# A change to a kernel

A Trainium2 kernel in Tile. Each change is traced through the code before it is run; then its result is given, and at the end why.

## The inputs

From the reference program:

~~~python
D_MODEL = 1024
BATCH = 1
SEQ = 1024
DEPTH = 1
DEC_BATCH = 1
DEC_SEQ = 32
PAST_LEN = 512
CHUNK = 64
D_MIX = D_MODEL
D_CONV = D_MIX // 2
D_RET = D_MIX - D_CONV
N_RET_HEADS = 4
HEAD_DIM = D_RET // N_RET_HEADS
CONV_WIDTH = 31
D_FF = 2816
ROPE_THETA = 10000.0
EPS = 1e-6
D_IN = 2 * D_CONV + 4 * D_RET
kernel_name = "hybrid_conformer_retention_stream_step"
_first_inputs = setup_inputs
_narrow_inputs = setup_inputs
~~~

The reference program's inputs, by name, type and shape:

~~~text
x_prompt: float32 [1, 1024, 1024]
x_sample: float32 [1, 32, 1024]
state_conv: float32 [1, 1, 30, 512]
state_ret: float32 [1, 1, 4, 128, 128]
ffn1_norm_pre: float32 [1, 1024]
ffn1_w_gate: float32 [1, 1024, 2816]
ffn1_w_up: float32 [1, 1024, 2816]
ffn1_w_down: float32 [1, 2816, 1024]
ffn1_norm_post: float32 [1, 1024]
mix_norm_pre: float32 [1, 1024]
w_in: float32 [1, 1024, 3072]
conv_w: float32 [1, 31, 512]
conv_b: float32 [1, 512]
conv_ln_g: float32 [1, 512]
conv_ln_b: float32 [1, 512]
ret_gn_g: float32 [1, 512]
w_out: float32 [1, 1024, 1024]
mix_norm_post: float32 [1, 1024]
ffn2_norm_pre: float32 [1, 1024]
ffn2_w_gate: float32 [1, 1024, 2816]
ffn2_w_up: float32 [1, 1024, 2816]
ffn2_w_down: float32 [1, 2816, 1024]
ffn2_norm_post: float32 [1, 1024]
~~~

## The kernel

This version passes the check below.

~~~python
import heapq
from contextlib import ExitStack
import numpy as np
import concourse.bass as bass
import concourse.tile as tile
from concourse import mybir
from concourse._compat import with_exitstack
F32 = mybir.dt.float32
F32R = mybir.dt.float32r
AF = mybir.ActivationFunctionType
ALU = mybir.AluOpType
P = 128
D = 1024
KD = D // P
FF = 2816
NF = FF // P
NP = NF // 2
TS = 32
TP = 1024
T = TS + TP
PAST = 512
Q = 264
HT = 2 * Q
GAP = 30
NCV = 4
CW = 31
H = 4
EPS = 1e-6
GAMMA = [1.0 - 2.0 ** (-5 - h) for h in range(H)]
NG, GW = 6, 88
RCH = [[(0, TS), (32, 124), (156, 124), (280, 124), (404, 124)],
       [(0, 106), (106, 106), (212, 106), (318, 105), (423, 105)]]
DBLK = [(0, 1), (1, 2), (3, 2), (5, 2), (7, 4)]
VEC = {}
_o = 0
for _n, _w in (("f1pre", 8), ("f1post", 8), ("mpre", 8), ("mpost", 8), ("f2pre", 8), ("f2post", 8),
               ("cw", NCV * CW), ("cb", NCV), ("lg", NCV), ("lb", NCV), ("gn", H), ("zc", H), ("ex", H)):
    VEC[_n] = _o
    _o += _w
NVEC = _o
WBUFS = 7
FBUFS = 4
TAP_STEP = 1.0
RET_DELAY = (4.0, 10.0, 4.0, 4.0)
NORM_DELAY = (2.0, 3.0)
BEGIN_DELAY = 2.0
SPILL_STEP = (1.4, 2.8, 5.6, 9.0)
POST_STEP = 3.0
NEXT_DELAY = (16.0, 3.0)
MM_US = 0.124
@with_exitstack
def layer_kernel(ctx: ExitStack, tc: tile.TileContext, a: dict, o: dict):
    nc = tc.nc
    PS = bass.MemoryType.PSUM
    cst = ctx.enter_context(tc.tile_pool(name="cst", bufs=1))
    tp = ctx.enter_context(tc.tile_pool(name="tp", bufs=8))
    wp = ctx.enter_context(tc.tile_pool(name="wp", bufs=WBUFS))
    fp = ctx.enter_context(tc.tile_pool(name="fp", bufs=FBUFS))
    sml = ctx.enter_context(tc.tile_pool(name="sml", bufs=2))
    psm = ctx.enter_context(tc.tile_pool(name="psm", bufs=1, space=PS))
    pss = ctx.enter_context(tc.tile_pool(name="pss", bufs=2, space=PS))
    drm = ctx.enter_context(tc.tile_pool(name="drm", bufs=1, space=bass.MemoryType.DRAM))
    vec = cst.tile([P, NVEC], F32, name="vec")
    idn = cst.tile([P, P], F32, name="idn")
    one = cst.tile([P, P], F32, name="one")
    msk = cst.tile([P, P], F32, name="msk")
    mhalf = cst.tile([P, 8], F32, name="mhalf")
    uid = [0]
    def nm(s):
        uid[0] += 1
        return f"{s}_{uid[0]}"
    now = [0.0]
    pend = []
    def at(t, fn):
        uid[0] += 1
        heapq.heappush(pend, (t, uid[0], fn))
    def later(dt, fn):
        at(now[0] + dt, fn)
    def advance(dt):
        now[0] += dt
        while pend and pend[0][0] <= now[0]:
            heapq.heappop(pend)[2]()
    def held(ins):
        if last_mm:
            tc.add_manual_dep(ins.ins, last_mm[0], mybir.DependencyInfo(
                mybir.DependencyClass.NoSync, mybir.DependencyReason.SCHED_ONLY), reason="load")
    def load(out, in_):
        held(nc.sync.dma_start(out=out, in_=in_))
    last_mm = []
    def step():
        t, _, fn = heapq.heappop(pend)
        now[0] = max(now[0], t)
        fn()
    def flush():
        while pend:
            step()
    def col(name, i):
        return vec[:, VEC[name] + i:VEC[name] + i + 1]
    def ftile(s):
        return fp.tile([P, 8, Q], F32, name=nm(s), tag="f")
    def gtile(s):
        return fp.tile([P, 8, Q], F32, name=nm(s), tag="g", bufs=2)
    def flat(x):
        return x.rearrange("p s c -> p (s c)")
    def stt(n, s, tag="st"):
        return pss.tile([P, 512], F32, name=nm(s), tag=tag)[:, :n]
    def split(x, n, dve):
        hi = wp.tile([P, 4 * P], F32R, name=nm("whi"), tag="wh")[:, :n]
        lo = wp.tile([P, 4 * P], F32R, name=nm("wlo"), tag="wl")[:, :n]
        nc.scalar.activation(hi, x[:, :n], AF.Copy)
        (nc.vector if dve else nc.gpsimd).tensor_tensor(lo, x[:, :n], hi, ALU.subtract)
        return hi, lo
    def raw():
        return wp.tile([P, 4 * P], F32, name=nm("raw"), tag="raw", bufs=5)
    def fetch(t, src, i, nk):
        nc.sync.dma_start(out=t.rearrange("p (k c) -> p k c", k=nk), in_=src[:, i])
    def prep(src, nk, kind, dve_lo):
        ws = []
        def seven():
            n = nk * P
            a11, a12, a21, a22, s2 = (raw()[:, :n] for _ in range(5))
            for t, i in ((a11, 0), (a21, 1), (a22, 2), (a12, 3)):
                fetch(t, src, i, nk)
            yield
            s1 = wp.tile([P, 4 * P], F32, name=nm("s1"), tag="s1", bufs=1)[:, :n]
            v = nc.vector
            v.tensor_tensor(s1, a21, a22, ALU.add)
            v.tensor_tensor(s2, s1, a11, ALU.subtract)
            v.tensor_tensor(a21, a11, a21, ALU.subtract)
            yield
            for p, x in enumerate((a11, s1, a12, s2, a12, a22, a21)):
                if p == 4:
                    v.tensor_tensor(a12, a12, s2, ALU.subtract)
                ws.append(split(x, n, p in dve_lo))
                yield
        def paired():
            n = nk * P
            r = [raw() for _ in range(4)]
            a11, s1, a12, s2, s4, a22, s3 = (r[p // 2][:, p % 2 * n:p % 2 * n + n] for p in range(7))
            for t, i in ((a11, 0), (s3, 1), (a22, 2), (a12, 3)):
                fetch(t, src, i, nk)
            yield
            v = nc.vector
            v.tensor_tensor(s1, s3, a22, ALU.add)
            v.tensor_tensor(s2, s1, a11, ALU.subtract)
            v.tensor_tensor(s4, a12, s2, ALU.subtract)
            v.tensor_tensor(s3, a11, s3, ALU.subtract)
            yield
            for p in range(4):
                m = n if p == 3 else 2 * n
                hi, lo = split(r[p], m, p in dve_lo)
                ws.extend((hi[:, o:o + n], lo[:, o:o + n]) for o in range(0, m, n))
                yield
        def plain():
            n = nk * P
            t = [raw()[:, :n] for _ in range(4)]
            for x, i in zip(t, (0, 3, 1, 2)):
                fetch(x, src, i, nk)
            yield
            yield
            for p, x in enumerate(t):
                ws.append(split(x, n, p in dve_lo))
                yield
        return ws, {"seven": seven, "paired": paired, "plain": plain}[kind]()
    PART = ((0, 0), (1, 0), (0, 1), (1, 1), (0, 2), (1, 3), (1, 2))
    def differences(b, d):
        v = nc.vector
        v.tensor_tensor(d[:, 0], b[:, 3], b[:, 0], ALU.subtract)
        v.tensor_tensor(d[:, 1], b[:, 2], d[:, 0], ALU.subtract)
        v.tensor_tensor(d[:, 2], b[:, 2], b[:, 3], ALU.subtract)
        v.tensor_tensor(d[:, 3], b[:, 1], d[:, 1], ALU.subtract)
    def ttiles():
        return [tp.tile([P, n, Q], F32R, name=nm(t), tag=t) for t, n in (("tah", 3), ("tal", 3), ("tbh", 4), ("tbl", 4))]
    def seven(t):
        return [(t[2 * a][:, i], t[2 * a + 1][:, i]) for a, i in PART]
    def tbuild(b, d, dst, j, kp):
        t = ttiles()
        nc.scalar.activation(t[0], b[:, 0:3], AF.Copy)
        nc.vector.tensor_tensor(t[1], b[:, 0:3], t[0], ALU.subtract)
        def rest():
            differences(b, d)
            nc.scalar.activation(t[2], d, AF.Copy)
            nc.vector.tensor_tensor(t[3], d, t[2], ALU.subtract)
            dst[j][kp] = seven(t)
        return t, rest
    def tplain(b, dst, j, kp):
        hi = tp.tile([P, 4, Q], F32R, name=nm("tbh"), tag="tbh")
        lo = tp.tile([P, 4, Q], F32R, name=nm("tbl"), tag="tbl")
        nc.scalar.activation(hi, b, AF.Copy)
        nc.vector.tensor_tensor(lo, b, hi, ALU.subtract)
        dst[j][kp] = four(hi, lo)
    def four(hi, lo):
        return [(hi[:, i], lo[:, i]) for i in (0, 3, 1, 2)]
    def pieces(f):
        return f[:, 0:4:3], f[:, 1:3]
    def bank(s, bufs):
        return psm.tile([P, 512], F32, name=nm(s), tag=s, bufs=bufs)[:, :Q]
    def ready(tj, nk):
        while len(tj) < nk or None in [tj.get(k) for k in range(nk)]:
            step()
    def visit_plain(ws, tj, nk, evict, after, between, early=False):
        blocks = [(m, s) for m in (0, 1) for s in (0, 1)]
        def part(m, s, k, ps):
            w = slice(k * P, (k + 1) * P)
            for i in (0, 1):
                (wh, wl), (xh, xl) = ws[2 * m + i], tj[k][2 * i + s]
                for n, (l, r) in enumerate(((wh, xh), (wh, xl), (wl, xh))):
                    mm = nc.tensor.matmul(ps, l[:, w], r, start=k == 0 and i == 0 and n == 0,
                                          stop=k == nk - 1 and i == 1 and n == 2)
            last_mm[:] = [mm.ins.name]
            advance(6 * MM_US)
        def out(m, s):
            return bank(*(("px", 2) if s == 0 else ("py", 1) if m else ("pz", 1)))
        if early:
            ps = {}
            for k in range(nk):
                while k not in tj:
                    step()
                for b in blocks:
                    if k == 0:
                        ps[b] = out(*b)
                    part(*b, k, ps[b])
                between()
            for b in blocks:
                evict(*b, ps[b])
        else:
            ready(tj, nk)
            for b in blocks:
                ps = out(*b)
                for k in range(nk):
                    part(*b, k, ps)
                between()
                evict(*b, ps)
        after()
    def visit(ws, tj, nk, dst, acc, after, between):
        ready(tj, nk)
        def first(to, ps):
            if acc:
                nc.vector.tensor_tensor(to, to, ps, ALU.add)
            else:
                nc.scalar.activation(to, ps, AF.Copy)
        def add(to, ps):
            nc.vector.tensor_tensor(to, to, ps, ALU.add)
        def product(p, ps, start):
            for k in range(nk):
                w = slice(k * P, (k + 1) * P)
                (wh, wl), (xh, xl) = ws[p], tj[k][p]
                for i, (l, r) in enumerate(((wh, xh), (wh, xl), (wl, xh))):
                    mm = nc.tensor.matmul(ps, l[:, w], r, start=start and k == 0 and i == 0,
                                          stop=k == nk - 1 and i == 2, skip_group_check=True)
                last_mm[:] = [mm.ins.name]
                advance(3 * MM_US)
            between()
        x = bank("px", 2)
        product(0, x, True)
        first(dst[0], x)
        z = bank("pz", 1)
        product(1, z, True)
        first(dst[3], z)
        y = bank("py", 1)
        product(2, y, True)
        add(dst[0], y)
        product(3, x, False)
        first(dst[1], x)
        product(4, z, False)
        add(dst[1], z)
        y = bank("py", 1)
        product(5, y, True)
        first(dst[2], y)
        product(6, x, False)
        add(dst[3], x)
        add(dst[2], x)
        after()
    program = []
    def unit(src, nk, visits, dve_lo=(), kind="seven"):
        program.append((src, nk, visits, dve_lo, kind))
    trickle = []
    def run():
        made = [prep(s, nk, kind, dl) for s, nk, _, dl, kind in program]
        made.append(([], iter(())))
        next(made[0][1])
        for _ in made[0][1]:
            pass
        next(made[1][1])
        for n, (src, nk, visits, _, kind) in enumerate(program):
            ws = made[n][0]
            nxt = made[n + 1][1]
            each = 4 if kind.startswith("plain") else 7
            total = each * len(visits)
            if n + 1 < len(program):
                nkind = program[n + 1][4]
                pieces_ = {"seven": 7, "paired": 4, "plain": 4}[nkind]
                if nkind == kind == "seven":
                    plan = [max(0, total - 8 - (total > 7) * 3)] + [total - 7 + i for i in range(7)]
                else:
                    plan = [0] + [total - 1 - (pieces_ - 1 - i) * max(1, min(2, (total - 1) // pieces_)) for i in range(pieces_)]
            else:
                plan = []
            count = [0]
            def between():
                i = count[0]
                count[0] += 1
                for _ in range(plan.count(i)):
                    next(nxt, None)
                while trickle and trickle[0][0] <= now[0]:
                    trickle.pop(0)[1]()
            for before, tj, dst, acc, after in visits:
                if before:
                    before()
                if kind == "plain":
                    visit_plain(ws, tj, nk, dst, after, between, acc)
                else:
                    visit(ws, tj, nk, dst(), acc, after, between)
            for _ in nxt:
                pass
            if n + 2 < len(program):
                next(made[n + 2][1])
            made[n] = None
    class Norm:
        def __init__(self, n):
            self.n, self.got = n, 0
        def add(self, x, dt=0.0):
            def first():
                sq = fp.tile([P, 4, Q], F32, name=nm("sq"), tag="sq", bufs=1)
                nc.scalar.activation(sq, x, AF.Square)
                a, b = sq[:, 0:4:2], sq[:, 1:4:2]
                if self.got:
                    nc.vector.tensor_tensor(self.ss, self.ss, a, ALU.add)
                    nc.vector.tensor_tensor(self.ss, self.ss, b, ALU.add)
                else:
                    self.ss = fp.tile([P, 2, Q], F32, name=nm("ss"), tag="ss", bufs=2)
                    nc.vector.tensor_tensor(self.ss, a, b, ALU.add)
                self.got += 1
            if dt:
                later(dt, first)
            else:
                first()
        def finish(self, inv, mul, done, dt=NORM_DELAY):
            def first():
                assert self.got == self.n
                sp = stt(8, "sp")
                for g in range(NG):
                    s, c = divmod(g * GW, Q)
                    nc.tensor.matmul(sp[:GW, g:g + 1], self.ss[:, s, c:c + GW], one[:, 0:1], start=True, stop=True)
                v = sml.tile([P, 8], F32, name=nm("v"), tag="v")[:GW, :NG]
                r = sml.tile([P, 8], F32, name=nm("r"), tag="r")
                nc.vector.tensor_scalar(v, sp[:GW, :NG], inv / mul ** 2, EPS / mul ** 2, ALU.mult, ALU.add)
                nc.gpsimd.tensor_tensor(r[:GW, :NG], v, mhalf[:GW, :NG], ALU.pow)
                def second():
                    rb = self.ss
                    for s in range(2):
                        bc = stt(Q, "bc", "op")
                        for c in range(Q // GW):
                            g = s * (Q // GW) + c
                            nc.tensor.matmul(bc[:, c * GW:(c + 1) * GW], r[:GW, g:g + 1].to_broadcast([GW, P]), idn[:GW, :GW],
                                             start=True, stop=True)
                        nc.scalar.activation(rb[:, s], bc, AF.Copy)
                    done(rb)
                later(dt[1], second)
            later(dt[0], first)
    def half(j):
        return slice(j * HT, (j + 1) * HT)
    def two(x):
        return x.rearrange("p (s c) -> p s c", s=2)
    def groups(fs):
        return [f[:, 4 * i:4 * i + 4] for f in fs for i in (0, 1)]
    def pre_norm(j, bs, nrm, g, dst, also=None, plain=False, dt=NORM_DELAY, then=lambda: None):
        def done(rb):
            if also is not None:
                ex = [tp.tile([P, 4, Q], F32R, name=nm("ex"), tag=t) for t in ("tbh", "tbl")]
            rest = []
            for kp, b in enumerate(bs):
                for i, x in enumerate(pieces(b)):
                    nc.vector.scalar_tensor_tensor(x, x, col(g, 2 * kp + i), rb, ALU.mult, ALU.mult)
                if plain:
                    tplain(b, dst, j, kp)
                    continue
                if kp % 2 == 0:
                    d = gtile("df")
                t, r = tbuild(b, d[:, 4 * (kp % 2):4 * (kp % 2) + 4], dst, j, kp)
                if also is not None:
                    hi, lo = (x[:, kp] for x in ex)
                    nc.scalar.activation(hi, b[:, 3], AF.Copy)
                    nc.vector.tensor_tensor(lo, b[:, 3], hi, ALU.subtract)
                    r11, r21, r22 = ((t[0][:, i], t[1][:, i]) for i in range(3))
                    also[j][kp] = [r11, (hi, lo), r21, r22]
                    rest.append(r)
                else:
                    r()
            for r in rest:
                r()
            then()
        nrm.finish(1.0 / D, 1.0, done, dt)
    def residual(j, res):
        xs = []
        for k in range(KD):
            t = "tah" if k % 2 else "tal"
            xs.append(tp.tile([P, 3, Q], F32, name=nm("xs"), tag=t)[:, 0:2])
            load(flat(xs[k]), res[k, :, half(j)])
        return xs
    def post_norm(j, fs, nrm, xs, g, mul, out, gpre, dst, also=None, plain=False):
        def done(rb):
            n2 = Norm(4)
            for kp, b in enumerate(groups(fs)):
                for k, y in zip((2 * kp, 2 * kp + 1), pieces(b)):
                    nc.vector.scalar_tensor_tensor(y, y, col(g, k), rb, ALU.mult, ALU.mult)
                    nc.vector.tensor_tensor(y, y, xs[k], ALU.add)
                    nc.sync.dma_start(out=two(out[k, :, half(j)]), in_=y)
                if gpre is not None:
                    n2.add(b, POST_STEP * (kp + 1))
            if gpre is not None:
                pre_norm(j, groups(fs), n2, gpre, dst, also if j == 0 else None, plain, NEXT_DELAY)
        nrm.finish(1.0 / D, mul, done)
    def ffn(xt, wgu, wdn, res, gpost, out, gpre, nxt, lead, first):
        hth = drm.tile([NP, 2, P, 7, Q], F32, name=nm("hth"))
        htl = drm.tile([NP, 2, P, 7, Q], F32, name=nm("htl"))
        hb = {}
        def up_unit(fp_, j):
            def gate_dst():
                f = hb[fp_, j] = ftile("h")
                return [f[:, i] for i in (0, 3, 1, 2)]
            def gate_after():
                f = hb[fp_, j]
                nc.scalar.activation(f[:, 0:4], f[:, 0:4], AF.Silu)
            def up_dst():
                f = hb[fp_, j]
                return [f[:, i] for i in (4, 7, 5, 6)]
            def up_after():
                f = hb[fp_, j]
                nc.vector.tensor_tensor(f[:, 0:4], f[:, 0:4], f[:, 4:8], ALU.mult)
                spill()
            def spill():
                f = hb.pop((fp_, j))
                raw4 = fp_ >= DBLK[-1][0]
                hi = fp.tile([P, 8, Q], F32R, name=nm("hh"), tag="g", bufs=2)
                lo = fp.tile([P, 8, Q], F32R, name=nm("hl"), tag="g", bufs=2)
                def part(a, b, o):
                    nc.scalar.activation(hi[:, a:b], f[:, a + o:b + o], AF.Copy)
                    nc.vector.tensor_tensor(lo[:, a:b], f[:, a + o:b + o], hi[:, a:b], ALU.subtract)
                def store():
                    n = 4 if raw4 else 7
                    nc.sync.dma_start(out=hth[fp_, j, :, :n], in_=hi[:, :n].bitcast(F32))
                    nc.sync.dma_start(out=htl[fp_, j, :, :n], in_=lo[:, :n].bitcast(F32))
                if raw4:
                    later(SPILL_STEP[0], lambda: part(0, 4, 0))
                    later(SPILL_STEP[2], store)
                    return
                later(SPILL_STEP[0], lambda: part(0, 3, 0))
                later(SPILL_STEP[1], lambda: differences(f[:, 0:4], f[:, 4:8]))
                later(SPILL_STEP[2], lambda: part(3, 7, 1))
                later(SPILL_STEP[3], store)
            def place(m, s):
                return hb[fp_, j][:, ((0, 3), (1, 2))[m][s]]
            def gate_before():
                hb[fp_, j] = ftile("h")
            def gate_evict(m, s, ps):
                nc.scalar.activation(place(m, s), ps, AF.Silu)
            def up_evict(m, s, ps):
                nc.vector.tensor_tensor(place(m, s), place(m, s), ps, ALU.mult)
            if j == 0 and fp_ < lead:
                return (gate_before, first[j], gate_evict, fp_ == 0, lambda: None), (None, first[j], up_evict, False, spill)
            return (None, xt[j], gate_dst, False, gate_after), (None, xt[j], up_dst, False, up_after)
        for j in (0, 1):
            for f in range(lead):
                for i in (0, 1):
                    unit(wgu[f, i], 4, [up_unit(f, j)[i]], () if j == 0 else (4,), "seven" if j else "plain")
        for f in range(lead, NP):
            vs = [up_unit(f, j) for j in (0, 1)]
            for i in (0, 1):
                v0, v1 = vs[0][i], vs[1][i]
                if f == NP - 1 and i == 1:
                    v1 = (lambda: build(0, 2, 8.0, 0.0), *v1[1:])
                unit(wgu[f, i], 4, [v0, v1])
        ys = [[], []]
        sums = [None, None]
        xs = [None, None]
        def alloc():
            for j in (0, 1):
                ys[j] += [ftile("ys"), ftile("ys")]
        hts = [[{}, {}] for _ in DBLK]
        def load_t(b, j, k):
            kp = DBLK[b][0] + k
            if b == len(DBLK) - 1:
                t = [tp.tile([P, 4, Q], F32R, name=nm(x), tag=x) for x in ("tbh", "tbl")]
                hts[b][j][k] = four(*t)
                parts = [(t[0], hth, slice(0, 4)), (t[1], htl, slice(0, 4))]
            else:
                t = ttiles()
                hts[b][j][k] = seven(t)
                parts = list(zip(t, (hth, htl, hth, htl), (slice(0, 3), slice(0, 3), slice(3, 7), slice(3, 7))))
            return [lambda x=x, n=n, src=src: load(x.bitcast(F32), src[kp, j, :, n]) for x, src, n in parts]
        def build(b, free, us, wait):
            nk = DBLK[b][1]
            todo = [(j, k) for j in (0, 1) for k in range(nk)]
            n = min(free, len(todo))
            for i, (j, k) in enumerate(todo):
                t = now[0] + (us / n * i if i < n else wait)
                parts = 2 if b == len(DBLK) - 1 else 4
                for q in range(parts):
                    def one(q=q, j=j, k=k):
                        if q == 0:
                            got[b, j, k] = load_t(b, j, k)
                        got[b, j, k][q]()
                    trickle.append((t + (us / n / parts * q if i < n else 0.0), one))
        got = {}
        for b, (k0, nk) in enumerate(DBLK):
            last = b == len(DBLK) - 1
            def dn_visit(m, j, before, b=b, last=last):
                def block(i, s):
                    return ys[j][m // 2][:, 4 * (m % 2) + ((0, 3), (1, 2))[i][s]]
                def dst():
                    return [block(i, s) for i in (0, 1) for s in (0, 1)]
                def evict(i, s, ps):
                    nc.vector.tensor_tensor(block(i, s), block(i, s), ps, ALU.add)
                def after():
                    if last:
                        if m == 0:
                            sums[j] = Norm(4)
                            xs[j] = residual(j, res)
                        sums[j].add(ys[j][m // 2][:, 4 * (m % 2):4 * (m % 2) + 4])
                        if m == 3:
                            post_norm(j, ys[j], sums[j], xs[j], gpost, 0.5, out, gpre, nxt, None, True)
                return (before, hts[b][j], evict if last else dst, not last and b > 0, after)
            def start(b=b, nk=nk):
                if b == 0:
                    alloc()
                if b + 1 < len(DBLK):
                    us = 21 * nk * MM_US
                    build(b + 1, 8 - 2 * nk, max(5 * us, 16.0), 7 * us)
            src = [wdn[m, :, :, k0:k0 + nk] for m in range(4)]
            if last:
                for j in (0, 1):
                    for m in range(4):
                        unit(src[m], nk, [dn_visit(m, j, None)], (), "plain")
            else:
                for m in range(4):
                    unit(src[m], nk, [dn_visit(m, j, start if m == j == 0 else None) for j in (0, 1)], (), "paired")
    def mixer(xt, wt):
        cd = drm.tile([NCV, P, T], F32, name="cd")
        rd = drm.tile([H, P, T], F32, name="rd")
        sd = drm.tile([H, P, P], F32, name="sd")
        cf = {}
        hf = {}
        U0 = 4 * Q
        S = {}
        turn = {}
        def conv_unit(i, j):
            nu = HT + (CW - 1) * (2 - j)
            def before():
                f = cf[i, j] = ftile("cu")
                u = flat(f)[:, U0:U0 + nu]
                if j == 0:
                    load(u[:, 0:CW - 1], a["sconv"][:, i, :])
                    held(nc.gpsimd.memset(u[:, CW - 1 + TS:2 * (CW - 1) + TS], 0.0))
                else:
                    nc.gpsimd.tensor_copy(u[:, 0:CW - 1], cf[i])
            def evict(m, s, ps):
                f = cf[i, j]
                u = flat(f)[:, U0:U0 + nu]
                if m == 0:
                    nc.scalar.activation(f[:, s], ps, AF.Sigmoid)
                else:
                    o0 = (CW - 1) * (2 - j) + s * Q
                    c0 = TS if j == s == 0 else 0
                    nc.vector.tensor_tensor(u[:, o0 + c0:o0 + Q], f[:, s, c0:], ps[:, c0:], ALU.mult)
                    if c0:
                        nc.vector.tensor_tensor(u[:, CW - 1:CW - 1 + TS], f[:, s, :TS], ps[:, :TS], ALU.mult)
            def after():
                f = cf[i, j]
                x = flat(f)
                u = x[:, U0:U0 + nu]
                if j == 0:
                    nc.sync.dma_start(out=o["convs"][:, i, :], in_=u[:, TS:TS + CW - 1])
                    tl = sml.tile([P, CW - 1], F32, name=nm("tl"), tag=f"tl{i}", bufs=1)
                    nc.gpsimd.tensor_copy(tl, u[:, nu - (CW - 1):])
                    cf[i] = tl
                else:
                    nc.sync.dma_start(out=o["convp"][:, i, :], in_=u[:, nu - (CW - 1):])
                m = nu - (CW - 1)
                cc = x[:, 0:m]
                w = VEC["cw"] + i * CW
                taps.append((i, j, u, cc, m, w, 0))
                if len(taps) == 1:
                    at(now[0], lambda: tap(now[0]))
            return (before, xt[j], evict, False, after)
        taps = []
        def tap(t0):
            i, j, u, cc, m, w, t = taps[0]
            if t == 0:
                nc.vector.tensor_scalar(cc, u[:, 0:m], vec[:, w:w + 1], col("cb", i), ALU.mult, ALU.add)
            else:
                nc.vector.scalar_tensor_tensor(cc, u[:, t:t + m], vec[:, w + t:w + t + 1], cc, ALU.mult, ALU.add)
            if t + 1 < CW:
                taps[0] = (i, j, u, cc, m, w, t + 1)
            else:
                taps.pop(0)
                cf.pop((i, j))
                if j == 0:
                    nc.sync.dma_start(out=cd[i, :, 0:TS], in_=cc[:, 0:TS])
                    nc.sync.dma_start(out=cd[i, :, TS:HT], in_=cc[:, TS + GAP:])
                else:
                    nc.sync.dma_start(out=cd[i, :, half(1)], in_=cc)
                done.add(("c", i, j))
                go_on(j)
            if taps:
                at(t0 + TAP_STEP, lambda: tap(t0 + TAP_STEP))
        done = set()
        def go_on(j):
            if ("x", j) not in done:
                return
            if all(("c", i, j) in done for i in range(NCV)) and ("cn", j) not in done:
                done.add(("cn", j))
                jobs.append(lambda: conv_norm(j))
            if all(("r", h, j) in done for h in range(H)) and ("rb", j) not in done:
                done.add(("rb", j))
                jobs.append(lambda: ret_build(j))
            next_job()
        jobs, busy = [], []
        def next_job():
            if jobs and not busy:
                busy.append(1)
                later(0.5, jobs.pop(0))
        def job_done():
            busy.clear()
            next_job()
        def conv_norm(j):
            f = gtile("cn")
            bs = groups([f])
            cs = [x for b in bs for x in pieces(b)]
            for i in range(NCV):
                load(cs[i], two(cd[i, :, half(j)]))
            s = fp.tile([P, 2, Q], F32, name=nm("cs"), tag="ss", bufs=2)
            for i in range(1, NCV):
                nc.vector.tensor_tensor(s, s if i > 1 else cs[0], cs[i], ALU.add)
            def mean():
                for b in range(2):
                    mb = stt(Q, "mb", "op")
                    nc.tensor.matmul(mb, one, s[:, b], start=True, stop=True)
                    for i in range(NCV):
                        nc.vector.scalar_tensor_tensor(cs[i][:, b], mb, -1.0 / (NCV * P), cs[i][:, b], ALU.mult, ALU.add)
                n2 = Norm(2)
                n2.add(bs[0], 3.0)
                n2.add(bs[1], 4.5)
                n2.finish(1.0 / (NCV * P), 1.0, scale, (7.0, 3.0))
            def scale(rb):
                for i in range(NCV):
                    nc.vector.tensor_tensor(cs[i], cs[i], rb, ALU.mult)
                    nc.scalar.activation(cs[i], cs[i], AF.Silu, scale=col("lg", i), bias=col("lb", i))
                    if i % 2:
                        tplain(bs[i // 2], wt, j, i // 2)
                job_done()
            later(5.0, mean)
        def ret_build(j):
            f = gtile("rf")
            for h in range(H):
                load(pieces(f[:, 4 * (h // 2):4 * (h // 2) + 4])[h % 2], two(rd[h, :, half(j)]))
            for i in (0, 1):
                tplain(f[:, 4 * i:4 * i + 4], wt, j, 2 + i)
            job_done()
        def head_unit(h, j):
            def qk_before():
                hf[h, j] = ftile("hd")
                if h == 0:
                    for x, t in (("cos", "tah"), ("sin", "tal")):
                        hf[x] = tp.tile([P, 3, Q], F32, name=nm(x), tag=t)[:, 0:2]
                        load(hf[x], two(a[x][:, half(j)]))
                hf["sw"] = [tp.tile([P, 3, Q], F32, name=nm("sw"), tag=t)[:, 0:2] for t in ("tah", "tal")]
            def qk_evict(m, s, ps):
                sw = hf["sw"][m][:, s]
                nc.scalar.activation(sw[0:64], ps[64:128], AF.Copy)
                nc.scalar.activation(sw[64:128], ps[0:64], AF.Copy)
                nc.vector.tensor_tensor(hf[h, j][:, 2 * m + s], ps, hf["cos"][:, s], ALU.mult)
            def qk_after():
                f = hf[h, j]
                for m, sw in enumerate(hf["sw"]):
                    t = f[:, 2 * m:2 * m + 2]
                    nc.vector.tensor_tensor(sw, sw, hf["sin"], ALU.mult)
                    nc.vector.tensor_tensor(t, t, sw, ALU.add)
            def vg_evict(m, s, ps):
                nc.scalar.activation(hf[h, j][:, 4 + 2 * m + s], ps, AF.Silu if m else AF.Copy)
            def vg_after():
                f = hf[h, j]
                t = {x: flat(f[:, 2 * i:2 * i + 2]) for i, x in enumerate("qkvg")}
                for c, (r0, L) in enumerate(RCH[j]):
                    retain(h, j, c, r0, L, t)
            return (qk_before, xt[j], qk_evict, False, qk_after), (None, xt[j], vg_evict, False, vg_after)
        def retain(h, j, c, r0, L, t):
            smp = j == 0 and c == 0
            rt = RET_DELAY
            q, k, v = (t[x][:, r0:r0 + L] for x in "qkv")
            def first():
                kvs = stt(3 * P, "kvs")
                kp, vp, sp = kvs[:, 0:P], kvs[:, P:2 * P], kvs[:, 2 * P:2 * P + L]
                nc.tensor.transpose(kp[:L], k, idn)
                nc.tensor.transpose(vp[:L], v, idn)
                nc.tensor.matmul(sp[:L], k, q, start=True, stop=True)
                kt = sml.tile([P, P], F32, name=nm("kt"), tag="kt")
                nc.scalar.activation(kt[:L], kp[:L], AF.Copy, scale=float(GAMMA[h] ** L))
                vt = sml.tile([P, P], F32, name=nm("vt"), tag="vt")
                nc.scalar.activation(vt[:L], vp[:L], AF.Copy, scale=vec[:L, VEC["zc"] + h:VEC["zc"] + h + 1])
                sm = sml.tile([P, P], F32, name=nm("sm"), tag="sm")
                nc.vector.tensor_tensor(sm[:L, :L], sp[:L], msk[:L, :L], ALU.mult)
                later(rt[0], lambda: second(kt, vt, sm))
            def second(kt, vt, sm):
                if smp:
                    R = sml.tile([P, P], F32, name=nm("st0"), tag="S", bufs=3)
                    load(R, a["sret"][:, h, :])
                elif j == 1 and c == 0:
                    R = sml.tile([P, P], F32, name=nm("st1"), tag="S", bufs=3)
                    load(R, sd[h])
                else:
                    R = S.get(h)
                uo = stt(2 * P, "uo", "op")
                up, op = uo[:, 0:P], uo[:, P:2 * P]
                nc.tensor.matmul(up, kt[:L], vt[:L], start=True, stop=True)
                nc.tensor.matmul(op[:L], sm[:L, :L], vt[:L], start=True, stop=R is None)
                if R is not None:
                    nc.tensor.matmul(op[:L], q, R, start=False, stop=True)
                Sn = sml.tile([P, P], F32, name=nm("S"), tag="S", bufs=3)
                if R is None:
                    nc.scalar.activation(Sn, up, AF.Copy)
                else:
                    nc.vector.scalar_tensor_tensor(Sn, R, float(GAMMA[h] ** L), up, ALU.mult, ALU.add)
                if smp:
                    nc.sync.dma_start(out=o["rets"][:, h, :], in_=Sn)
                else:
                    S[h] = Sn
                    if r0 + L == HT:
                        nc.sync.dma_start(out=o["retp"][:, h, :] if j else sd[h], in_=Sn)
                bs = sml.tile([P, 6], F32, name=nm("bs"), tag="bs")
                mv = sml.tile([P, 2], F32, name=nm("mv"), tag="mv")
                nc.vector.bn_stats(bs[:L], op[:L])
                nc.vector.bn_aggr(mv[:L], bs[:L])
                rs = sml.tile([P, 2], F32, name=nm("rs"), tag="rs")
                nc.vector.tensor_scalar(rs[:L, 0:1], mv[:L, 1:2], vec[:L, VEC["ex"] + h:VEC["ex"] + h + 1], None, ALU.add)
                nc.gpsimd.tensor_tensor(rs[:L, 1:2], rs[:L, 0:1], mhalf[:L, 0:1], ALU.pow)
                on = sml.tile([P, P], F32, name=nm("on"), tag="on")
                nc.vector.tensor_scalar(on[:L], op[:L], mv[:L, 0:1], rs[:L, 1:2], ALU.subtract, ALU.mult)
                later(rt[1], lambda: third(on))
            def third(on):
                rp = stt(L, "rp")
                nc.tensor.transpose(rp, on[:L], idn[:L, :L])
                r = t["g"][:, r0:r0 + L]
                nc.vector.scalar_tensor_tensor(r, rp, col("gn", h), r, ALU.mult, ALU.mult)
                if c == len(RCH[j]) - 1:
                    nc.sync.dma_start(out=rd[h, :, half(j)], in_=t["g"])
                    hf.pop((h, j))
                    done.add(("r", h, j))
                    go_on(j)
            at = max(now[0] + rt[2], turn.get(h, 0.0))
            turn[h] = at + rt[3]
            later(at - now[0], first)
        def free(j):
            done.add(("x", j))
            go_on(j)
        return conv_unit, head_unit, free
    def out_proj(wt, res, gpost, out, gpre, nxt, also):
        ys = [[], []]
        sums = [None, None]
        xs = []
        def o_visit(m, j):
            def before():
                if m % 2 == 0:
                    ys[j].append(ftile("ys"))
            def evict(i, s, ps):
                nc.scalar.activation(ys[j][m // 2][:, 4 * (m % 2) + ((0, 3), (1, 2))[i][s]], ps, AF.Copy)
            def after():
                if m == 0:
                    sums[j] = Norm(4)
                    if j == 0:
                        xs[:] = [residual(0, res), residual(1, res)]
                sums[j].add(ys[j][m // 2][:, 4 * (m % 2):4 * (m % 2) + 4])
                if m == 3:
                    post_norm(j, ys[j], sums[j], xs[j], gpost, 1.0, out, gpre, nxt, also)
            return (before, wt[j], evict, False, after)
        for j in (0, 1):
            for m in range(4):
                unit(a["wo"][m], 4, [o_visit(m, j)], kind="plain")
    x1 = drm.tile([KD, P, T], F32, name="x1")
    x2 = drm.tile([KD, P, T], F32, name="x2")
    xt = [[{}, {}] for _ in range(4)]
    nc.sync.dma_start(out=vec, in_=a["vec"])
    nc.vector.memset(one, 1.0)
    nc.vector.memset(mhalf, -0.5)
    first = [[{}, {}], [{}, {}]]
    def fetch_x(j, q):
        f = ftile("x")
        for k in range(4):
            to = pieces(f[:, 4 * (k // 2):4 * (k // 2) + 4])[k % 2]
            nc.sync.dma_start(out=to, in_=two(a["x"][4 * q + k, :, half(j)]))
        return f
    inp = [[fetch_x(j, q) for q in (0, 1)] for j in (0, 1)]
    nc.sync.dma_start(out=idn, in_=a["idn"])
    nc.sync.dma_start(out=msk, in_=a["msk"])
    def begin(j):
        bs = groups(inp[j])
        nrm = Norm(4)
        for i, b in enumerate(bs):
            nrm.add(b, 0.0 if j == 0 else 2.0 * i)
        pre_norm(j, bs, nrm, "f1pre", xt[0], first[0] if j == 0 else None, False, (0.0, 0.0) if j == 0 else (10.0, 3.0),
                 (lambda: later(BEGIN_DELAY, lambda: begin(1))) if j == 0 else lambda: None)
    begin(0)
    ffn(xt[0], a["wgu1"], a["wd1"], a["x"], "f1post", x1, "mpre", xt[1], 3, first[0])
    conv, head, free = mixer(xt[1], xt[2])
    win = a["win"]
    def cu(i, j):
        unit(win[i], 4, [conv(i, j)], kind="plain")
    def hu(h, j):
        for i, v in enumerate(head(h, j)):
            unit(win[4 + 2 * h + i], 4, [v], kind="plain")
    for j in (0, 1):
        cu(0, j)
        cu(1, j)
        hu(0, j)
        cu(2, j)
        hu(1, j)
        cu(3, j)
        hu(2, j)
        hu(3, j)
        src, nk, ((b, tj, dst, acc, after),), dl, pl = program[-1]
        def then(after=after, j=j):
            after()
            free(j)
        program[-1] = (src, nk, [(b, tj, dst, acc, then)], dl, pl)
    out_proj(xt[2], x1, "mpost", x2, "f2pre", xt[3], first[1])
    ffn(xt[3], a["wgu2"], a["wd2"], x2, "f2post", o["y"], None, None, 3, first[1])
    run()
    flush()
def constants():
    half = P // 2
    pos = np.concatenate([np.arange(PAST, PAST + TS), np.arange(TP)]).astype(np.float32)
    inv = (np.float64(10000.0) ** (-np.arange(half) / half)).astype(np.float32)
    ang = (pos[None, :] * inv[:, None]).astype(np.float32).astype(np.float64)
    cos, sin = np.cos(ang), np.sin(ang)
    s = P ** -0.5
    g = np.array(GAMMA)
    i = np.arange(P)
    msk = i[None, :] >= i[:, None]
    zc = s * g[None, :] ** (-(i[:, None] + 1.0))
    ex = EPS * g[None, :] ** (-2.0 * (i[:, None] + 1.0))
    f = lambda v: np.ascontiguousarray(v, dtype=np.float32)
    return dict(
        cos=f(np.concatenate([cos, cos])), sin=f(np.concatenate([-sin, sin])),
        msk=f(msk), idn=f(np.eye(P)),
    ), f(np.concatenate([zc, ex], axis=1))
def kernel(**inputs):
    import concourse.bacc as bacc
    from concourse.bass_utils import run_bass_kernel_spmd
    w = {k: np.asarray(v) for k, v in inputs.items()}
    def blocks(m, pairs):
        t = m.reshape(m.shape[0] // P, P, m.shape[1] // P, P)
        return np.ascontiguousarray(np.stack([
            np.stack([t[0::2, :, c1], t[0::2, :, c2], t[1::2, :, c2], t[1::2, :, c1]], axis=0).transpose(2, 0, 1, 3)
            for c1, c2 in pairs]))
    def cols(v):
        return v.reshape(-1, P).T
    arrays, tails = constants()
    x = np.concatenate([w["x_sample"][0], w["x_prompt"][0]], axis=0)
    arrays["x"] = np.ascontiguousarray(x.T).reshape(KD, P, T)
    even = lambda n: [(2 * i, 2 * i + 1) for i in range(n // 2)]
    for i in ("1", "2"):
        arrays["wgu" + i] = np.stack([blocks(w[f"ffn{i}_w_gate"][0], even(NF)), blocks(w[f"ffn{i}_w_up"][0], even(NF))], axis=1)
        arrays["wd" + i] = blocks(w[f"ffn{i}_w_down"][0], even(KD))
    arrays["win"] = blocks(w["w_in"][0], [(4 + i, i) for i in range(NCV)] + [p for h in range(H) for p in ((8 + h, 12 + h), (16 + h, 20 + h))])
    arrays["wo"] = blocks(w["w_out"][0], even(KD))
    arrays["sconv"] = np.ascontiguousarray(w["state_conv"][0, 0].T.reshape(NCV, P, CW - 1).transpose(1, 0, 2))
    arrays["sret"] = np.ascontiguousarray(w["state_ret"][0, 0].transpose(1, 0, 2))
    arrays["vec"] = np.ascontiguousarray(np.concatenate(
        [cols(w[n][0]) for n in ("ffn1_norm_pre", "ffn1_norm_post", "mix_norm_pre", "mix_norm_post", "ffn2_norm_pre", "ffn2_norm_post")]
        + [w["conv_w"][0].T.reshape(NCV, P, CW).transpose(1, 0, 2).reshape(P, NCV * CW)]
        + [cols(w[n][0]) for n in ("conv_b", "conv_ln_g", "conv_ln_b", "ret_gn_g")] + [tails], axis=1))
    nc = bacc.Bacc("TRN2", target_bir_lowering=False, num_devices=1, dynamic_dma_scratch_size=1024)
    ins = {k: nc.dram_tensor("in_" + k, v.shape, mybir.dt.from_np(v.dtype), kind="ExternalInput").ap() for k, v in arrays.items()}
    shapes = {"y": (KD, P, T), "convp": (P, NCV, CW - 1), "convs": (P, NCV, CW - 1), "retp": (P, H, P), "rets": (P, H, P)}
    outs = {k: nc.dram_tensor("out_" + k, s, F32, kind="ExternalOutput").ap() for k, s in shapes.items()}
    with tile.TileContext(nc, schedule_with_timeline_sim=True) as tc:
        layer_kernel(tc, ins, outs)
    r = run_bass_kernel_spmd(nc, [{"in_" + k: v for k, v in arrays.items()}], core_ids=[0]).results[0]
    y = r["out_y"].reshape(D, T).T
    conv = lambda v: v.transpose(2, 1, 0).reshape(1, 1, CW - 1, NCV * P)
    ret = lambda v: v.transpose(1, 0, 2)[None, None]
    return (np.ascontiguousarray(y[None, TS:]), np.ascontiguousarray(y[None, :TS]), conv(r["out_convp"]), ret(r["out_retp"]),
            conv(r["out_convs"]), ret(r["out_rets"]))
~~~

## The check

Each version is built for the chip and then run in the instruction-level simulator with its race detector on. The run must end, and the outputs must be finite and agree with the reference within bounds. A version can fail by a data race, a semaphore race, a deadlock, NaN or inf, wrong values, a read of memory that it has not written, or a refusal by the build. The simulator fills memory that was never written with NaN and refuses most reads of bytes that still belong to an earlier tile. Tile gives a tile its slot at its first write; tiles of one tag take their slots in the order in which the code first writes them, while other ready work may be reordered; a deadlock over slots is found when the kernel is built.

## Change 1, to the kernel above

~~~diff
--- before.py
+++ after.py
@@ -41,9 +41,10 @@
 WBUFS = 7
 FBUFS = 4
 TAP_STEP = 1.0
-RET_DELAY = (4.0, 10.0, 4.0, 4.0)
+RET_DELAY = (6.0, 11.0, 4.0, 5.0)
+SPREAD = 5.0
 NORM_DELAY = (2.0, 3.0)
-BEGIN_DELAY = 2.0
+BEGIN_DELAY = 8.0
 SPILL_STEP = (1.4, 2.8, 5.6, 9.0)
 POST_STEP = 3.0
 NEXT_DELAY = (16.0, 3.0)
@@ -133,10 +134,11 @@
                     v.tensor_tensor(a12, a12, s2, ALU.subtract)
                 ws.append(split(x, n, p in dve_lo))
                 yield
-        def paired():
+        def packed():
             n = nk * P
-            r = [raw() for _ in range(4)]
-            a11, s1, a12, s2, s4, a22, s3 = (r[p // 2][:, p % 2 * n:p % 2 * n + n] for p in range(7))
+            per = 4 // nk
+            r = [raw() for _ in range((6 + per) // per)]
+            a11, s1, a12, s2, s4, a22, s3 = (r[p // per][:, p % per * n:p % per * n + n] for p in range(7))
             for t, i in ((a11, 0), (s3, 1), (a22, 2), (a12, 3)):
                 fetch(t, src, i, nk)
             yield
@@ -146,9 +148,9 @@
             v.tensor_tensor(s4, a12, s2, ALU.subtract)
             v.tensor_tensor(s3, a11, s3, ALU.subtract)
             yield
-            for p in range(4):
-                m = n if p == 3 else 2 * n
-                hi, lo = split(r[p], m, p in dve_lo)
+            for p, x in enumerate(r):
+                m = min(per, 7 - p * per) * n
+                hi, lo = split(x, m, p in dve_lo)
                 ws.extend((hi[:, o:o + n], lo[:, o:o + n]) for o in range(0, m, n))
                 yield
         def plain():
@@ -161,7 +163,7 @@
             for p, x in enumerate(t):
                 ws.append(split(x, n, p in dve_lo))
                 yield
-        return ws, {"seven": seven, "paired": paired, "plain": plain}[kind]()
+        return ws, {"seven": seven, "packed": packed, "plain": plain}[kind]()
     PART = ((0, 0), (1, 0), (0, 1), (1, 1), (0, 2), (1, 3), (1, 2))
     def differences(b, d):
         v = nc.vector
@@ -275,10 +277,11 @@
     def unit(src, nk, visits, dve_lo=(), kind="seven"):
         program.append((src, nk, visits, dve_lo, kind))
     trickle = []
-    def run():
+    def run(opening):
         made = [prep(s, nk, kind, dl) for s, nk, _, dl, kind in program]
         made.append(([], iter(())))
         next(made[0][1])
+        opening()
         for _ in made[0][1]:
             pass
         next(made[1][1])
@@ -289,7 +292,7 @@
             total = each * len(visits)
             if n + 1 < len(program):
                 nkind = program[n + 1][4]
-                pieces_ = {"seven": 7, "paired": 4, "plain": 4}[nkind]
+                pieces_ = {"seven": 7, "packed": (7 * program[n + 1][1] + 3) // 4, "plain": 4}[nkind]
                 if nkind == kind == "seven":
                     plan = [max(0, total - 8 - (total > 7) * 3)] + [total - 7 + i for i in range(7)]
                 else:
@@ -319,9 +322,10 @@
     class Norm:
         def __init__(self, n):
             self.n, self.got = n, 0
-        def add(self, x, dt=0.0):
-            def first():
-                sq = fp.tile([P, 4, Q], F32, name=nm("sq"), tag="sq", bufs=1)
+        def add(self, x, dt=0.0, sq=None):
+            def first(sq=sq):
+                if sq is None:
+                    sq = fp.tile([P, 4, Q], F32, name=nm("sq"), tag="sq", bufs=1)
                 nc.scalar.activation(sq, x, AF.Square)
                 a, b = sq[:, 0:4:2], sq[:, 1:4:2]
                 if self.got:
@@ -364,16 +368,22 @@
         return x.rearrange("p (s c) -> p s c", s=2)
     def groups(fs):
         return [f[:, 4 * i:4 * i + 4] for f in fs for i in (0, 1)]
-    def pre_norm(j, bs, nrm, g, dst, also=None, plain=False, dt=NORM_DELAY, then=lambda: None):
+    def pre_norm(j, bs, nrm, g, dst, also=None, plain=False, dt=NORM_DELAY, then=lambda: None, slow=False):
         def done(rb):
             if also is not None:
                 ex = [tp.tile([P, 4, Q], F32R, name=nm("ex"), tag=t) for t in ("tbh", "tbl")]
             rest = []
-            for kp, b in enumerate(bs):
+            def scaled(kp, b):
                 for i, x in enumerate(pieces(b)):
                     nc.vector.scalar_tensor_tensor(x, x, col(g, 2 * kp + i), rb, ALU.mult, ALU.mult)
                 if plain:
                     tplain(b, dst, j, kp)
+            for kp, b in enumerate(bs):
+                if slow:
+                    later(SPREAD * kp, lambda kp=kp, b=b: scaled(kp, b))
+                    continue
+                scaled(kp, b)
+                if plain:
                     continue
                 if kp % 2 == 0:
                     d = gtile("df")
@@ -398,19 +408,25 @@
             xs.append(tp.tile([P, 3, Q], F32, name=nm("xs"), tag=t)[:, 0:2])
             load(flat(xs[k]), res[k, :, half(j)])
         return xs
-    def post_norm(j, fs, nrm, xs, g, mul, out, gpre, dst, also=None, plain=False):
+    def post_norm(j, fs, nrm, xs, g, mul, out, gpre, dst, also=None, plain=False, slow=False):
         def done(rb):
             n2 = Norm(4)
-            for kp, b in enumerate(groups(fs)):
+            def pair(kp, b):
                 for k, y in zip((2 * kp, 2 * kp + 1), pieces(b)):
                     nc.vector.scalar_tensor_tensor(y, y, col(g, k), rb, ALU.mult, ALU.mult)
                     nc.vector.tensor_tensor(y, y, xs[k], ALU.add)
                     nc.sync.dma_start(out=two(out[k, :, half(j)]), in_=y)
                 if gpre is not None:
-                    n2.add(b, POST_STEP * (kp + 1))
+                    n2.add(b, 1.5 if slow else POST_STEP * (kp + 1))
+            for kp, b in enumerate(groups(fs)):
+                if slow:
+                    later(SPREAD * kp, lambda kp=kp, b=b: pair(kp, b))
+                else:
+                    pair(kp, b)
             if gpre is not None:
-                pre_norm(j, groups(fs), n2, gpre, dst, also if j == 0 else None, plain, NEXT_DELAY)
-        nrm.finish(1.0 / D, mul, done)
+                pre_norm(j, groups(fs), n2, gpre, dst, also if j == 0 else None, plain,
+                         (4 * SPREAD, 4.0) if slow else NEXT_DELAY, slow=slow)
+        nrm.finish(1.0 / D, mul, done, (4.0, 4.0) if slow else NORM_DELAY)
     def ffn(xt, wgu, wdn, res, gpost, out, gpre, nxt, lead, first):
         hth = drm.tile([NP, 2, P, 7, Q], F32, name=nm("hth"))
         htl = drm.tile([NP, 2, P, 7, Q], F32, name=nm("htl"))
@@ -519,7 +535,7 @@
                             xs[j] = residual(j, res)
                         sums[j].add(ys[j][m // 2][:, 4 * (m % 2):4 * (m % 2) + 4])
                         if m == 3:
-                            post_norm(j, ys[j], sums[j], xs[j], gpost, 0.5, out, gpre, nxt, None, True)
+                            post_norm(j, ys[j], sums[j], xs[j], gpost, 0.5, out, gpre, nxt, None, True, j == 1 and gpre is not None)
                 return (before, hts[b][j], evict if last else dst, not last and b > 0, after)
             def start(b=b, nk=nk):
                 if b == 0:
@@ -534,7 +550,7 @@
                         unit(src[m], nk, [dn_visit(m, j, None)], (), "plain")
             else:
                 for m in range(4):
-                    unit(src[m], nk, [dn_visit(m, j, start if m == j == 0 else None) for j in (0, 1)], (), "paired")
+                    unit(src[m], nk, [dn_visit(m, j, start if m == j == 0 else None) for j in (0, 1)], (), "packed")
     def mixer(xt, wt):
         cd = drm.tile([NCV, P, T], F32, name="cd")
         rd = drm.tile([H, P, T], F32, name="rd")
@@ -735,7 +751,9 @@
                 nc.vector.tensor_scalar(rs[:L, 0:1], mv[:L, 1:2], vec[:L, VEC["ex"] + h:VEC["ex"] + h + 1], None, ALU.add)
                 nc.gpsimd.tensor_tensor(rs[:L, 1:2], rs[:L, 0:1], mhalf[:L, 0:1], ALU.pow)
                 on = sml.tile([P, P], F32, name=nm("on"), tag="on")
-                nc.vector.tensor_scalar(on[:L], op[:L], mv[:L, 0:1], rs[:L, 1:2], ALU.subtract, ALU.mult)
+                nb = sml.tile([P, 1], F32, name=nm("nb"), tag="nb")
+                nc.gpsimd.scalar_tensor_tensor(nb[:L], mv[:L, 0:1], -1.0, rs[:L, 1:2], ALU.mult, ALU.mult)
+                nc.scalar.activation(on[:L], op[:L], AF.Identity, scale=rs[:L, 1:2], bias=nb[:L])
                 later(rt[1], lambda: third(on))
             def third(on):
                 rp = stt(L, "rp")
@@ -789,17 +807,24 @@
             to = pieces(f[:, 4 * (k // 2):4 * (k // 2) + 4])[k % 2]
             nc.sync.dma_start(out=to, in_=two(a["x"][4 * q + k, :, half(j)]))
         return f
-    inp = [[fetch_x(j, q) for q in (0, 1)] for j in (0, 1)]
-    nc.sync.dma_start(out=idn, in_=a["idn"])
-    nc.sync.dma_start(out=msk, in_=a["msk"])
+    inp = [None, None]
+    def opening():
+        inp[0] = [fetch_x(0, q) for q in (0, 1)]
+        nc.sync.dma_start(out=idn, in_=a["idn"])
+        at(0.0, lambda: begin(0))
+        at(0.0, others)
+    def others():
+        inp[1] = [fetch_x(1, q) for q in (0, 1)]
+        nc.sync.dma_start(out=msk, in_=a["msk"])
     def begin(j):
         bs = groups(inp[j])
         nrm = Norm(4)
+        if j == 0:
+            sq = [gtile("sq"), gtile("sq")]
         for i, b in enumerate(bs):
-            nrm.add(b, 0.0 if j == 0 else 2.0 * i)
+            nrm.add(b, 0.0 if j == 0 else 2.0 * i, sq[i // 2][:, 4 * (i % 2):4 * (i % 2) + 4] if j == 0 else None)
         pre_norm(j, bs, nrm, "f1pre", xt[0], first[0] if j == 0 else None, False, (0.0, 0.0) if j == 0 else (10.0, 3.0),
                  (lambda: later(BEGIN_DELAY, lambda: begin(1))) if j == 0 else lambda: None)
-    begin(0)
     ffn(xt[0], a["wgu1"], a["wd1"], a["x"], "f1post", x1, "mpre", xt[1], 3, first[0])
     conv, head, free = mixer(xt[1], xt[2])
     win = a["win"]
@@ -809,14 +834,8 @@
         for i, v in enumerate(head(h, j)):
             unit(win[4 + 2 * h + i], 4, [v], kind="plain")
     for j in (0, 1):
-        cu(0, j)
-        cu(1, j)
-        hu(0, j)
-        cu(2, j)
-        hu(1, j)
-        cu(3, j)
-        hu(2, j)
-        hu(3, j)
+        for x in ("h0", "c0", "c1", "h1", "c2", "h2", "c3", "h3") if j == 0 else ("c0", "c1", "h0", "c2", "h1", "c3", "h2", "h3"):
+            (cu if x[0] == "c" else hu)(int(x[1]), j)
         src, nk, ((b, tj, dst, acc, after),), dl, pl = program[-1]
         def then(after=after, j=j):
             after()
@@ -824,7 +843,7 @@
         program[-1] = (src, nk, [(b, tj, dst, acc, then)], dl, pl)
     out_proj(xt[2], x1, "mpost", x2, "f2pre", xt[3], first[1])
     ffn(xt[3], a["wgu2"], a["wd2"], x2, "f2post", o["y"], None, None, 3, first[1])
-    run()
+    run(opening)
     flush()
 def constants():
     half = P // 2
~~~

### Trace

1. The diff, in order.
 - Constants: `RET_DELAY` becomes 6/11/4/5, `SPREAD` is new, `BEGIN_DELAY` becomes 8. Emission times only.
 - `paired` becomes `packed`: tags `raw` (5), `wh`, `wl` (7), column slices; `pieces_` changes with it.
 - `run(opening)`: loads and `begin(0)` move behind the first weight fetch.
 - `Norm.add` takes `sq`; `begin(0)` passes two tiles of tag `g` (2).
 - `pre_norm` and `post_norm` gain `slow`, used by the first FFN's j=1; touches `ss` (2), `f` (4), `tah/tal`, `tbh/tbl`.
 - `retain`: one DVE op becomes a GpSimd op, a new tile `nb`, and an ACT Identity.
 - Mixer order for j=0: h0, c0, c1, h1, c2, h2, c3, h3.

2. `packed`, nk=1. `per=4`, `(6+4)//4` = 2 raws. p=0..3 are columns 0..511 of r0, p=4..6 columns 0..383 of r1. Split widths are `min(4,7)*128` = 512 and `min(4,3)*128` = 384, so only written columns are read. `ws` gets 4+3 = 7 entries in the order a11, s1, a12, s2, s4, a22, s3, as before. For nk=2: `per=2`, 4 raws, widths 512, 512, 512, 256. All three lines agree with `product(p)`.

3. Do the splits overrun the 7 `wh` slots? `pieces_` is (7+3)//4 = 2 and 17//4 = 4, the yield counts. From a `seven` unit (total 14) the plan is [0, 11, 13]. The first split reuses piece 0, whose last matmul is product 0 of visit two, count 7. From nk=2 to nk=2 the fourth split, at 13, reuses a slot last read at count 8. Closed. No use of the name "paired" is left.

4. `opening`. Does anything read `inp` before it is filled? `opening()` fills `inp[0]` and queues `begin(0)`, then `others`, at 0.0, ordered by uid. Unit 0 is early: `while k not in tj: step()` pops `begin(0)`, then `others` (fills `inp[1]`, loads `msk`), then the norm's two stages with delays 0. `done` fills `first[0][0]`. `begin(1)` comes at 8. `idn` is loaded in `opening`, ahead of its first use. `vec`, `one` and `mhalf` are written before `run`. Closed.

5. Tag `g` at the start: sq, sq, df, df, then df, df of j=1, then hh, hl. The sq tiles are last read by the `ss` adds, before the first df is written. `begin(1)` adds at about 8, 10, 12, 14, finishes at 18, and `done` comes near 22.3, ahead of the first spill at 23.8+1.4. `got == n` holds. The ninth `tbh` tile (ex plus 4 plus 4) waits for ex, last read in unit 5. Unit 5 needs `f` slots for h0, h1, h2 only; these come from the four input tiles, released without that `tbh`. No cycle.

6. `slow`. Let t be the end of the last FFN1 unit; a unit is 16 × 0.744 = 11.9. `done` runs near t+8.9 = T0; pairs at T0+0, 5, 10, 15; adds 1.5 later, the last near T0+17. The finish is at T0+20, so the assert holds. The second `done` is near t+33.5; `scaled` at 33.5, 38.7, 43.9, 49.1. `ss` holders: sums[1] (to about t+24) and n2. The j=0 pair ended near t−24, and the next user, `conv_norm(0)`, comes only after the 12 mixer units, which end near t+143. Two slots suffice. `kp=kp, b=b` binds the loop values; `xs` and `rb` stay referenced. The consumer of `xt[1][1]` comes only after t+143.

7. Tag `f` in the new mixer order: is there a slot deadlock? ys[1] holds two. hd(0) is first written near t+3, cu(0) at t+23.8. cu(1) is first written in its `before()` at t+35.7, by a load and a `memset`, while ys[1][0] is still to be read by `scaled` kp=1 at t+38.7. So a first write stands ahead of the release it needs. Does that reader depend on cu(1)? It needs `rb` (33.5), x, and `tbh/tbl` slots freed at t. It runs on DVE and ACT, and the first DVE or ACT access of cu(1) is the evict after four parts, emitted after that `scaled` call. Only the SP load and the GpSimd memset wait, and neither feeds the reader. No cycle.

8. The rest of tag `f`: hd lives 4+20+17 = 41 past its vg unit, and taps take 31 each in a queue. With E the end of j=0's units: at E the holders are h2 (to E+5), h3 (to E+41), cu3 (to E+17) and the new cu0. c2 at E+47.6 takes h3's slot; h1 near E+62 takes cu0's (E+48); c3 at E+83 takes cu1's (E+79); h2 near E+98 takes h0's (E+89); h3 near E+122 takes cu2's (E+110). Four suffice. `tah/tal`: xs[1] holds 4 each to t+24, and cos/sin and sw use the freed 4.

9. Retention. first(n) at 5n, second at 5n+6, third at 5n+17. kt, vt, sm (2): first(n+2) at 5n+10 follows second(n). `on` (2): on(n+2) is written at 5n+16, ahead of the transpose of on(n) at 5n+17. Is this a cycle? The transpose needs on(n) and an `st` bank; that bank needs at most kvs(n+3) consumed, which needs kt(n+1) released by second(n+1), which needs uo(n−1) released, going back to earlier chunks only. No cycle. `S` (3) is touched by one head at a time: h2's last second precedes h3's first by about 4.

10. New operands. nb = (mean × −1) × rs; `on` = rs·op + nb = (op − mean)·rs, the old value up to rounding. The GpSimd op reads only SBUF tiles, `mv[:L, 0:1]` and `rs[:L, 1:2]`, both written just before, so the Trainium skill's ban on PSUM for that engine is kept. ACT reads PSUM `op` with `[L,1]` pointer scale and bias, which the skill allows, and computes func(scale·in + bias). The pow and the new op sit on one engine; Tile orders that pair and the two engines reading the `uo` bank. The Trainium skill does not say whether GpSimd takes `scalar_tensor_tensor`; a small build risk remains.

11. Space: cst 2368, tp 118272, wp 40960, fp 59136, sml 6464+64 = 6528; sum 227264 bytes. 224 KiB less the 1024 set by `dynamic_dma_scratch_size` is 228352. It fits by 1088 if that setting is the whole carveout, and growth is 64 bytes. PSUM tags are unchanged at 8 banks.

12. No fault was found. The riskiest access is the first write of cu(1) ahead of the last read of ys[1][0]; it closes because `scaled(1, b)` is emitted before that unit's first evict and needs nothing of it. The forecast is a pass, with a residue for the GpSimd op and slot order.

Verdict before the run: it passes the check (chance of passing: 83 in 100).

### Result

The version was refused by the build.

~~~text
ValueError: I-9787: Engine Pool is invalid for TensorScalarPtr instruction. Must be DVE. A scalar_tensor_tensor runs only on the Vector engine (DVE), and the compiler refuses the program. Use nc.vector.scalar_tensor_tensor
  line 213, in part: advance(6 * MM_US)
  line 83, in advance: heapq.heappop(pend)[2]()
  line 719, in <lambda>: later(rt[0], lambda: second(kt, vt, sm))
  line 755, in second: nc.gpsimd.scalar_tensor_tensor(nb[:L], mv[:L, 0:1], -1.0, rs[:L, 1:2], ALU.mult, ALU.mult)
~~~

## Trying a fix

The message says that a `scalar_tensor_tensor` runs only on the Vector engine, and that Pool is invalid for it. Its line 755 is the new `nc.gpsimd.scalar_tensor_tensor(nb[:L], ...)` in `second`; lines 719, 83 and 213 are only the delayed call reached from `advance` in `part`. Change 1 added it to form the bias of the ACT Identity. Step 10 named this instruction as a build risk and left it open. To keep the ACT Identity, the repair can supply the same negative mean times `rs` on an engine that takes the instruction. The Vector engine takes the operands as they stand, and the replaced `tensor_scalar` ran there with the same waits. A Pool `tensor_tensor` would give the product without the sign and need a further operation. Every other `scalar_tensor_tensor` printed is already issued through `nc.vector`; the other Pool arithmetic is `tensor_tensor`.

~~~diff
--- before.py
+++ after.py
@@ -753,5 +753,5 @@
                 on = sml.tile([P, P], F32, name=nm("on"), tag="on")
                 nb = sml.tile([P, 1], F32, name=nm("nb"), tag="nb")
-                nc.gpsimd.scalar_tensor_tensor(nb[:L], mv[:L, 0:1], -1.0, rs[:L, 1:2], ALU.mult, ALU.mult)
+                nc.vector.scalar_tensor_tensor(nb[:L], mv[:L, 0:1], -1.0, rs[:L, 1:2], ALU.mult, ALU.mult)
                 nc.scalar.activation(on[:L], op[:L], AF.Identity, scale=rs[:L, 1:2], bias=nb[:L])
                 later(rt[1], lambda: third(on))
~~~

The patched line uses the engine that the message asks for, with the operands unchanged. Both inputs start at partition 0, and `on` still equals (op − mean)·rs up to rounding. No tile or space is added. The Vector engine now waits for the Pool power before `nb`, as it did before the old `tensor_scalar`. The refusal came early, so a slot deadlock in tag `f`, the narrow SBUF margin or the Identity operands could still show; a pass is likelier. Chance of passing: 82 in 100.

The patched version passed the check.

The pass confirms that the bias was refused only for its engine, and that the `Identity` form, the slots of tag `f` and the SBUF total hold in the build and the simulator; the patched version was not run on a chip. The patch cures the fault for the check and adds no order beyond the data. It gives up Pool for the small `nb` operation, while the subtraction and scaling of `op` stay on ACT.

## Why change 1 failed

The rule that decides the case comes from the build's message: the operation is tied to the Vector engine, wherever its operands lie. The ban on PSUM for GpSimd is kept here and does not decide it. Before the change, one `nc.vector.tensor_scalar` formed `on` directly, so no bias was needed and Pool did only the `pow` in this place, as a `tensor_tensor`.

On a chip. The build refuses this version, so no program exists and nothing reaches a chip.

The trace in hindsight. Step 10 met the deciding line and weighed it too lightly. It tested the memory of the operands, left "a small build risk", and step 12 forecast a pass. The skill's Vector page names `scalar_tensor_tensor` among the instructions whose start partitions the compiler compares. In the printed kernel every earlier call of that name is on `nc.vector`, while the arithmetic on Pool is `tensor_tensor`, in `pow` and in `split`. This was the only new pairing of operation and engine on Pool, so it deserved the main weight.

Step 9 holds: with `first(n)` at 5n, `on(n+2)` is written at 5n+16 and `on(n)` is transposed at 5n+17, without a cycle. The patched version keeps these delays and passed, as it does with the order in tag `f` of steps 7 and 8 and the space of step 11.

To carry over. When a change moves arithmetic to GpSimd, check that the exact operation exists on that engine, not only that its operands are in SBUF; `scalar_tensor_tensor` is refused anywhere but on the Vector engine.
